# A change to a kernel

A Trainium2 kernel in raw Bass. Each change is traced through the code before it is run; then its result is given, and at the end why.

## The inputs

From the reference program:

~~~python
D_MODEL = 1024
BATCH = 1
SEQ = 256
DEPTH = 1
ATT_HEADS = 8
ATT_KV_HEADS = 2
ATT_HEAD_DIM = 64
ATT_GROUP = ATT_HEADS // ATT_KV_HEADS
WINDOW = 128
ATT_BLOCK = 128
RET_HEADS = 4
RET_KEY_DIM = 128
RET_VAL_DIM = 256
RET_CHUNK = 128
D_FF = -(-8 * D_MODEL // (3 * 256)) * 256
EPS = 1e-6
ATT_Q_W = ATT_HEADS * ATT_HEAD_DIM
ATT_KV_W = ATT_KV_HEADS * ATT_HEAD_DIM
RET_QK_W = RET_HEADS * RET_KEY_DIM
RET_V_W = RET_HEADS * RET_VAL_DIM
IN_WIDTHS = (ATT_Q_W, ATT_KV_W, ATT_KV_W, RET_QK_W, RET_QK_W, RET_V_W, RET_V_W, D_MODEL, D_MODEL)
D_IN = sum(IN_WIDTHS)
CHUNK = 64
MIX_A_WIDTH = D_MODEL // 2
MIX_B_WIDTH = D_MODEL - MIX_A_WIDTH
A_GROUPS = 8
A_GROUP_DIM = MIX_A_WIDTH // A_GROUPS
A_BLOCK = 128
B_HEADS = 8
B_HEAD_DIM = MIX_B_WIDTH // B_HEADS
B_LEFT_CHUNKS = 8
B_BAND = (B_LEFT_CHUNKS + 1) * CHUNK
REL_CLIP = 128
PEER_HEADS = 8
PEER_NKEYS = 128
PEER_EXPERTS = PEER_NKEYS * PEER_NKEYS
PEER_QDIM = 256
PEER_HALF = PEER_QDIM // 2
PEER_TOPK = 16
def setup_inputs(seed=0):
    out = dict(first_inputs(seed))
    for name, value in second_inputs(seed + 1).items():
        if name != "x":
            out[name + "_2"] = value
    return out
def setup_inputs(seed=0):
    import zlib
    import numpy as np
    out = dict(_drawn_inputs(seed))
    spreads = {}
    factors = {'norm_mix': 3.041,
     'att_sinks': 9.862,
     'ret_gn_gain': 6.869,
     'norm_ffn': 3.694,
     'ln_mix_g_2': 3.991,
     'gmlp_norm_g_2': 20.04,
     'q_norm_g_2': 8.0,
     'k_norm_g_2': 8.0,
     'rel_bias_2': 22.477,
     'ln_ffn_g_2': 64.0,
     'gmlp_b_s_2': 3.485}
    for name, (base, spread) in spreads.items():
        noise = np.random.default_rng([zlib.crc32(name.encode()), seed]).standard_normal(out[name].shape)
        drawn = base * np.exp(spread * noise) if base else spread * noise
        out[name] = __import__('jax').numpy.asarray(drawn.astype(out[name].dtype))
    for name, factor in factors.items():
        out[name] = (out[name] * factor).astype(out[name].dtype)
    return out
~~~

## The kernel

This version passes the check below. Parts that the changes do not touch are left out, as marked.

~~~python
import math
from contextlib import ExitStack
# ... lines 3 to 10 stand in the diff
    ALU, ACT, AX = mybir.AluOpType, mybir.ActivationFunctionType, mybir.AxisListType
    ds = bass.ds
    P = 128
    S, D = x.shape[1], x.shape[2]
    TB = S // P
    KD = D // P
    EPS = 1e-6
    MASKED = -1e30
    HEADS, KV_HEADS, HD = 8, 2, 64
    GROUP = HEADS // KV_HEADS
    RH, RK, RV = 4, 128, 256
    FF = w_gate.shape[2]
    IN2 = w_in_2.shape[2]
    HALF = D // 2
    NKEYS, TOPK, PEER_HEADS = 128, 16, 8
    HP = 2 * PEER_HEADS
    REL = rel_bias_2.shape[2]
    CHUNK = 512
# ... lines 29 to 33 left out
    RET_SCALE = RK ** -0.5
    HD_SCALE = HD ** -0.5
    C_IN, C_ATT, C_RET, C_OUT, C_FF, C_DOWN, C_IN2, C_OUT2, C_QUERY, C_END = 0, 12, 14, 16, 18, 29, 40, 45, 47, 51
# ... lines 37 to 39 left out
        at, first = 0, {}
# ... lines 41 to 44 left out
    TR = numbered(("q_att", 2), ("k_att", 1), ("ret_qk", 4), ("p_att", 6),
                  ("ret", 4), ("merged", 4), ("norm2", 4), ("ff", 11), ("norm3", 4),
                  ("qk_band", 4), ("p_0", 2), ("p_1a", 2), ("mixed_10", 1), ("mixed_00", 1), ("p_1b", 2), ("norm4_00", 1), ("mixed_01", 1),
                  ("norm4_10", 1), ("first_q", 1), ("mixed_11", 1), ("norm4_01", 1), ("second_q", 1), ("norm4_11", 1),
                  ("q_0_1", 1), ("q_1", 2), ("q_2", 2), ("q_3", 2))
# ... lines 50 to 55 left out
    RS = numbered(("norm1", 1), ("ret", 1), ("norm2", 2), ("final", 2), ("band", 1), ("gate", 1), ("norm4", 2))
    NORM = numbered(("norm2", 1), ("norm3", 1), ("norm4", 1))
    HEAD_Q = CHUNK // 2
    M_SECOND = C_OUT2 + 1
    RIGHT_FILLED, LEFT_FILLED = C_OUT2 + 1, C_OUT2 + 2
    FILLED_FIRST, FILLED_SECOND = C_OUT2 + 3, C_OUT2 + 4
    FREED_OUT2 = [(C_OUT2 + 1) // 2 + 1, C_OUT2 // 2 + 1]
    FREED_SECOND = [FREED_OUT2[1] + 2, FREED_OUT2[1] + 1]
# ... lines 64 to 70 stand in the diff
    ROWS = PEER_HEADS * TOPK
    APART = TOPK - 2
    WARM = 16
    ctx = ExitStack()
    with ctx:
        def sb(name, shape, dt=f32):
            return ctx.enter_context(nc.sbuf_tensor(name, shape, dt))
        def sem(name):
            return ctx.enter_context(nc.semaphore(name))
        RAW, BIG, ARENA = 4 * 2048, TB * IN1 + 512, 12288
        AT_RAW = 0
        AT_BIG = AT_RAW + RAW
# ... lines 83 to 89 left out
        def at(name, offset, shape, dt=f32):
            return nc.alloc_sbuf_tensor_at(name, shape, dt, offset=slab_at + 4 * offset)
        x_sb = sb("x_sb", [P, TB, D])
        hT = [sb("hT_hi", [P, KD, S], f32r), sb("hT_lo", [P, KD, S], f32r)]
        gains_xT = sb("gains_xT", [P, G_COLS + TB * D])
        gains = gains_xT[:, 0:G_COLS]
        xn = gains_xT[:, G_COLS:G_COLS + TB * D].rearrange("p (b d) -> p b d", b=TB)
# ... lines 97 to 100 left out
        query_hi_at = at("query_hi", AT_RAW + 4096, [P, 4, 2, CHUNK], f32r)
        late_raw = at("late_raw", AT_LATE, [P, 4, 2, CHUNK])
        uv_at = [AT_BIG + 2 * D * i for i in range(4)] + [AT_ARENA + 8192, AT_SPARE, AT_BIG + 10240, AT_ARENA + 2048]
# ... lines 104 to 111 stand in the diff
        gate_row = at("gate_row", AT_BIG + 11264, [P, HALF])
        junk = at("junk", AT_ARENA, [P, 8, CHUNK])
# ... lines 114 to 117 left out
        ret_qk = at("ret_qk", AT_ARENA + 8704, [P, RH, 2, S])
# ... lines 119 to 151 left out
        ss = sb("ss", [P, 32])
        var = sb("var", [P, 32])
        sd = sb("sd", [P, 32])
        rstd = sb("rstd", [P, 32])
        newton = sb("newton", [P, 32])
        mx = sb("mx", [P, TB, HEADS])
# ... lines 158 to 165 stand in the diff
        cand = at("cand", T + 512, [P, TOPK * TOPK])
        cand_rest = at("cand_rest", T + 768, [P, TOPK * TOPK])
        hit = at("hit", T + 1024, [P, TOPK, TOPK])
        expert = [at(f"expert{i}", T + 1280 + TOPK * i, [P, TOPK], u32) for i in range(2)]
        diag = [at(f"diag{i}", T + 1536 + 128 * i, [P, P]) for i in range(4)]
        tk_top = sb("tk_top", [P, 2, TOPK])
        tk_ix = sb("tk_ix", [P, 2, TOPK], u32)
        tk_ixf = sb("tk_ixf", [P, 2, TOPK])
        best = [sb(f"best{i}", [P, TOPK]) for i in range(2)]
        pos = sb("pos", [P, TOPK], u32)
        pos_ij = sb("pos_ij", [P, 2, TOPK], u32)
        pos_f = sb("pos_f", [P, 2, TOPK])
        picked = sb("picked", [P, 2, TOPK])
        eidx_f = sb("eidx_f", [P, TOPK])
        neg_best = [sb(f"neg_best{i}", [P, 1]) for i in range(2)]
        g_exp = [sb(f"g_exp{i}", [P, TOPK]) for i in range(2)]
# ... lines 182 to 196 stand in the diff
        hi_ready, lo_ready = sem("hi_ready"), sem("lo_ready")
        out2_hi_ready, out2_lo_ready = sem("out2_hi_ready"), sem("out2_lo_ready")
        first_hi_ready, first_lo_ready = sem("first_hi_ready"), sem("first_lo_ready")
        third_landed, fourth_landed = [sem(f"third_landed{q}") for q in range(4)], [sem(f"fourth_landed{q}") for q in range(4)]
        w_used = sem("w_used")
        g_filled = [sem("g_filled0"), sem("g_filled1")]
        g_free = [sem(f"g_free{i}") for i in range(4)]
        tr_hi = sem("tr_hi")
        tr_filled = sem("tr_filled")
        tr_out = [sem("tr_out0"), sem("tr_out1")]
        mm_filled = sem("mm_filled")
# ... lines 208 to 214 stand in the diff
        sink_ready = sem("sink_ready")
        ret_kd_ready, ret_qd_ready, ret_ready = sem("ret_kd_ready"), sem("ret_qd_ready"), sem("ret_ready")
        merged_ready, ff_silu_ready = sem("merged_ready"), sem("ff_silu_ready")
        gate_v_ready, gated_ready, qk_normed = sem("gate_v_ready"), sem("gated_ready"), sem("qk_normed")
        rel_filled, rel_stored, rel_loaded = sem("rel_filled"), sem("rel_stored"), sem("rel_loaded")
        expert_ready, best_ready, gexp_done = sem("expert_ready"), sem("best_ready"), sem("gexp_done")
        row_free, row_dotted = sem("row_free"), sem("row_dotted")
        row_landed = [sem(f"row_landed{i}") for i in range(RING)]
        keys_landed = sem("keys_landed")
        v_landed = [sem("v_landed0"), sem("v_landed1")]
        half_added = sem("half_added")
        soft_ready, gelu_done, wgt_done, diag_ready = sem("soft_ready"), sem("gelu_done"), sem("wgt_done"), sem("diag_ready")
        out_ready, stored = sem("out_ready"), sem("stored")
        dve_held, pool_held = sem("dve_held"), sem("pool_held")
        dve_step, pool_step = sem("dve_step"), sem("pool_step")
        class Steps:
            def __init__(self, engine, own):
                self.engine, self.own, self.n = engine, own, 0
            def put(self, ins):
                ins.then_inc(self.own, 1)
                self.n = self.n + 1
            def settle(self):
                self.engine.wait_ge(self.own, self.n)
            def link(self, ins):
                self.put(ins)
                self.settle()
# ... lines 241 to 267 left out
        def _(sp):
            def load_x(b):
                sp.dma_start(x_sb[:, b, :], x[0, b * P:(b + 1) * P, :]).then_inc(x_landed[b], 16)
            def load_xt(piece, k, n):
                cols = slice(G_COLS + k * S if k else 0, G_COLS + (k + n) * S)
# ... lines 273 to 290 left out
            def load_ff(c, par, at):
                for half in range(2):
                    half_free(c, half)
                    dst = raw[:, par, half, :].rearrange("p (k n) -> p k n", k=KD // 2)
# ... lines 295 to 353 left out
            sp.dma_start(out[0, 0:P, :], xn[:, 0, :]).then_inc(stored, 16)
            for i, n in enumerate((1, 0)):
                sp.wait_ge(out_ready, i + 2)
                sp.dma_start(out[0, P:2 * P, n * CHUNK:(n + 1) * CHUNK], xn[:, 1, n * CHUNK:(n + 1) * CHUNK]).then_inc(stored, 16)
            sp.wait_ge(stored, 16 * 3)
        @block.gpsimd
        def _(pool):
# ... lines 361 to 375 left out
            pool.dma_start(rel_ext[:, 127:127 + REL], rel_bias_2[0]).then_inc(rel_loaded, 16)
            pool.dma_start(sinks[:], att_sinks[0].partition_broadcast(P)).then_inc(sinks_landed, 16)
            pool.wait_ge(decay_made, RH)
            nc.gpsimd.affine_select(out=decay_t[:], in_=decay_t[:], compare_op=ALU.is_ge, fill=0.0, base=0,
                                    pattern=[[0, RH], [1, P]], channel_multiplier=-1).then_inc(decay_masked, 1)
            pool.wait_ge(rel_filled, 1)
            pool.dma_start(rel_dram[:], rel_ext[:]).then_inc(rel_stored, 16)
# ... lines 383 to 391 stand in the diff
            LAST = TB * PEER_HEADS - 1
            def gather(k, par, width=2 * D):
                nc.gpsimd.indirect_dma_start(
                    out=uv_ring[k % RING][:, 0:width], out_offset=None, in_=peer_uv,
                    in_offset=bass.IndirectOffsetOnAxis(ap=expert[par][:, k:k + 1], axis=0),
# ... lines 397 to 428 left out
        def _(act):
# ... lines 430 to 444 left out
            def squares(b, half, spill=None):
                cols = slice(half * CHUNK, (half + 1) * CHUNK)
# ... lines 447 to 460 left out
            def tile_out(c, par, b, dst, func=ACT.Copy, scale=1.0, width=CHUNK):
                act.wait_ge(g_filled[b], c + 1)
                nc.scalar.activation(dst, gemm[2 * par + b][:, 0:width], func, scale=scale).then_inc(g_free[2 * par + b], 1)
            def pairs_out(c, par, dst, scale):
                for b in range(TB):
                    act.wait_ge(g_filled[b], c + 1)
                    nc.scalar.activation(dst(b).rearrange("p (i g d) -> p g i d", i=PAIRS, g=2),
                                         gemm[2 * par + b][:].rearrange("p (g i d) -> p g i d", g=2, i=PAIRS), ACT.Copy,
                                         scale=scale(b)).then_inc(g_free[2 * par + b], 1)
# ... lines 470 to 477 left out
            def tr_out_copy(n, dst, rows=P, scale=1.0, tiles=4):
                act.wait_ge(tr_filled, n + 1)
                nc.scalar.activation(dst, trb[n % 2][0:rows, :].rearrange("p (k t) -> p k t", k=tiles), ACT.Copy, scale=scale).then_inc(tr_out[n % 2], 1)
            def mm_out_copy(n, dst):
                act.wait_ge(mm_filled, n + 1)
                nc.scalar.activation(dst, mmb[n % 2][:], ACT.Copy).then_inc(mm_out[n % 2], 1)
            def hi_columns(name, jobs=range(4), dst=hT[0], gain=None):
                for n in jobs:
                    half, b = job_of(name, n)
                    t = TR[name] + n
                    act.wait_ge(tr_filled, t + 1)
                    if gain is None:
                        nc.scalar.activation(dst[:, 4 * half:4 * half + 4, b * P:(b + 1) * P],
                                             trb[t % 2][:].rearrange("p (k t) -> p k t", k=4), ACT.Copy).then_inc(tr_hi, 1)
                    else:
                        for k in range(4):
# ... lines 494 to 512 stand in the diff
            for q in range(4):
                if q < 3:
                    act.wait_ge(xt_landed[q], 16)
                for k in (2 * q, 2 * q + 1):
                    nc.scalar.activation(hT[0][:, k, :], xT[:, k, :], ACT.Copy, scale=gains[:, G_MIX + k:G_MIX + k + 1]).then_inc(xt_hi, 1)
# ... lines 518 to 529 left out
            for h in range(RH):
                nc.scalar.activation(decay_q[:, h, :], q_pos[:], ACT.Exp, scale=log_decay[h])
                nc.scalar.activation(decay_k[:, h:h + 1], k_age[:], ACT.Exp, scale=log_decay[h])
                nc.scalar.activation(decay_t[:, h, :], age[:], ACT.Exp, scale=log_decay[h]).then_inc(decay_made, 1)
# ... lines 534 to 553 left out
            for b in range(TB):
# ... lines 555 to 557 left out
                nc.scalar.activation(attT[0][:, :, b * P:(b + 1) * P], mmb[m % 2][:].rearrange("p (k t) -> p k t", k=4), ACT.Copy).then_inc(tr_hi, 1)
# ... lines 559 to 578 left out
            hi_columns("merged", (0, 1))
            hi_at(16)
            hi_columns("merged", (2, 3))
            hi_at(17)
# ... lines 583 to 589 stand in the diff
                    act.wait_ge(g_filled[b], c + 1)
                    nc.scalar.activation(ff_silu[:, par, b, :], gemm[2 * par + b][:, 0:256], ACT.Silu,
                                         scale=scales[:, SC_FFN + b:SC_FFN + b + 1]).then_inc(ff_silu_ready, 1)
            def ff_hi(f, par):
                p = (TR["ff"] + par) % 2
                act.wait_ge(tr_filled, f + (TR["ff"] + 1))
                nc.scalar.activation(ffT[0][:, ds(f * 2, 2), :].rearrange("p k t -> p (k t)"), trb[p][:], ACT.Copy).then_inc(tr_hi, 1)
# ... lines 597 to 619 left out
            def squares_of(b, half, at, ready, count):
                act.wait_ge(ready, count)
                nc.scalar.activation(junk[:, at + 2 * b + half, :], x_sb[:, b, half * CHUNK:(half + 1) * CHUNK], ACT.Square,
                                     scale=D ** -0.5, accum_out=ss[:, at + 2 * b + half:at + 2 * b + half + 1]).then_inc(squared, 1)
            def root_at(at, job):
# ... lines 625 to 633 stand in the diff
            root_at(0, RS["final"])
            hi_at(C_IN2 + 1, quarters=(0,))
# ... lines 636 to 654 left out
            for b in range(TB):
                act.wait_ge(g_free[b], (C_IN2 + 2) // 2 + 1)
                nc.scalar.activation(xn[:, b, 0:HALF], proj2[:, b, HALF:D], ACT.Square, accum_out=ss[:, b:b + 1]).then_inc(squared, 1)
# ... lines 658 to 680 left out
            def query_hi(n, quarters):
                for q in quarters:
# ... lines 683 to 692 left out
                    nc.scalar.activation(query_main(0, n, q), query_raw(n, q, QUERY_COLS[n]), ACT.Copy).then_inc(hi_ready, 1)
# ... lines 694 to 705 left out
            one_hi_columns("mixed_00", 0, 0)
# ... lines 707 to 710 left out
            nc.scalar.preload_act_table(ACT.Sqrt)
            out2_main_hi(3)
# ... lines 713 to 723 stand in the diff
                return scales[:, SC_PEER + b:SC_PEER + b + 1]
            def first_query():
                scaled("norm4", 1)
                act.wait_ge(g_filled[0], FILLED_FIRST)
                nc.scalar.activation(neg_dist[:], gemm[2][:, 0:HEAD_Q], ACT.Copy, scale=query_scale(0)).then_inc(g_free[2], 1)
                t = TR["first_q"]
                act.wait_ge(tr_filled, t + 1)
                for i, turned in enumerate((age, q_pos)):
                    ins = nc.scalar.activation(turned[:], trb[t % 2][:, i * P:(i + 1) * P], ACT.Copy)
                ins.then_inc(tr_out[t % 2], 1)
                m = MM["first_s"]
                act.wait_ge(mm_filled, m + 1)
                nc.scalar.activation(tk_work[:], mmb[m % 2][:, 0:2 * P], ACT.Copy).then_inc(mm_out[m % 2], 1)
            def second_out():
                act.wait_ge(g_filled[0], FILLED_SECOND)
                nc.scalar.activation(qp[:, 0, HEAD_Q:CHUNK], gemm[2][:, HEAD_Q:CHUNK], ACT.Copy, scale=query_scale(0)).then_inc(g_free[2], 1)
            def second_columns():
                t = TR["second_q"]
                act.wait_ge(tr_filled, t + 1)
                nc.scalar.activation(qpT[:, 2:4, 0:P], trb[t % 2][:, 0:2 * P].rearrange("p (k t) -> p k t", k=2), ACT.Copy).then_inc(tr_out[t % 2], 1)
            def second_scores():
                m = MM["second_s"]
                act.wait_ge(mm_filled, m + 1)
                nc.scalar.activation(peer_sc[:, 1, :], mmb[m % 2][:, 0:2 * P], ACT.Copy).then_inc(mm_out[m % 2], 1)
            def queries_out(n, b):
                scaled("norm4", b + 1)
                act.wait_ge(g_filled[b], FILLED_SECOND + n)
                nc.scalar.activation(qp[:, b, :], gemm[2 + b][:], ACT.Copy, scale=query_scale(b)).then_inc(g_free[2 + b], 1)
# ... lines 752 to 764 left out
            one_hi_columns("mixed_11", 1, 1)
            query_hi(0, range(4))
            second_out()
# ... lines 768 to 779 stand in the diff
            def weigh(n, par, b, exp_next=True, after={}):
                act.wait_ge(soft_ready, n + 1)
                for k in range(TOPK):
# ... lines 783 to 785 left out
                    nc.scalar.activation(hid_g[par][:, k:k + 1], hid[par][:, k:k + 1], ACT.Gelu_apprx_tanh,
                                         scale=scales[:, SC_PEER + b:SC_PEER + b + 1]).then_inc(gelu_done, 1)
                    act.wait_ge(gelu_done, n * TOPK + (k + 1))
                    nc.scalar.activation(wgt[par][:, k:k + 1], hid_g[par][:, k:k + 1], ACT.Copy, scale=g_soft[par][:, k:k + 1]).then_inc(wgt_done, 1)
                    act.wait_ge(wgt_done, n * TOPK + (k + 1))
                    act.wait_ge(row_free, n * TOPK + (RING + k - 3))
                    nc.scalar.activation(diag[k % 4][:], ident[:], ACT.Copy, scale=wgt[par][:, k:k + 1]).then_inc(diag_ready, 1)
# ... lines 793 to 818 left out
        def _(dve):
            me = Steps(dve, dve_step)
            V = nc.vector
            def lo(prev, par, n=1024, quarters=range(4)):
                for q in quarters:
                    dve.wait_ge(hi_ready, prev * 4 + (q + 5) if prev is not None else q + 1)
                    V.tensor_tensor(w_split[1][:, q, 0:n], raw[:, par, q // 2, (q % 2) * n:(q % 2 + 1) * n],
                                    w_split[0][:, q, 0:n].bitcast(f32), ALU.subtract).then_inc(lo_ready, 1)
            def lo_at(c, **kw):
                lo(c - 1, c % 2, **kw)
            def lo_columns(name, jobs=range(4), gain=None):
                for n in jobs:
                    half, b = job_of(name, n)
                    t = TR[name] + n
                    dve.wait_ge(tr_hi, SPLIT[name] + n + 1)
                    if gain is None:
                        V.tensor_tensor(hT[1][:, 4 * half:4 * half + 4, b * P:(b + 1) * P], trb[t % 2][:].rearrange("p (k t) -> p k t", k=4),
                                        hT[0][:, 4 * half:4 * half + 4, b * P:(b + 1) * P].bitcast(f32), ALU.subtract).then_inc(tr_out[t % 2], 1)
                    else:
                        for k in range(4):
                            g = gain + 4 * half + k
                            ins = V.scalar_tensor_tensor(out=hT[1][:, 4 * half + k, b * P:(b + 1) * P], in0=trb[t % 2][:, k * P:(k + 1) * P],
# ... lines 841 to 850 stand in the diff
                dve.wait_ge(tr_filled, n + 1)
                V.tensor_copy(dst, src).then_inc(tr_out[n % 2], 1)
            def inverse_root(at, width, job, dst=None, done=None):
                dve.wait_ge(sd_ready, job + 1)
                r, t, v = rstd[:, at:at + width], newton[:, at:at + width], var[:, at:at + width]
                me.link(V.reciprocal(r, sd[:, at:at + width]))
# ... lines 857 to 862 left out
                ins = V.tensor_tensor(r if dst is None else dst, r, t, ALU.mult)
                if done is None:
                    me.link(ins)
                else:
                    ins.then_inc(done, 1)
            def both_variances(at, eps=EPS):
                return V.scalar_tensor_tensor(out=var[:, at // 2:at // 2 + TB], in0=ss[:, at:at + 2 * TB:2], scalar=eps, in1=ss[:, at + 1:at + 2 * TB:2],
                                              op0=ALU.add, op1=ALU.add)
# ... lines 871 to 879 stand in the diff
                    V.scalar_tensor_tensor(out=hT[1][:, k, :], in0=xT[:, k, :], scalar=gains[:, G_MIX + k:G_MIX + k + 1],
                                           in1=hT[0][:, k, :].bitcast(f32), op0=ALU.mult, op1=ALU.subtract).then_inc(xt_split, 1)
# ... lines 882 to 885 left out
            inverse_root(0, TB, RS["norm1"], dst=scales[:, SC_MIX:SC_MIX + TB])
# ... lines 887 to 909 left out
            def alibi_scores(jobs):
                for n in jobs:
# ... lines 912 to 914 left out
                    for h in range(hn):
                        ins = V.scalar_tensor_tensor(out=probs_of[b][:, h0 + h, :], in0=neg_dist[:, 2 * P - w:2 * P], scalar=slopes[h0 + h],
# ... lines 917 to 933 left out
            for b in range(TB):
                ins = V.tensor_tensor(sink_e[:, b, :], sinks[:], mx[:, b, :], ALU.subtract)
# ... lines 936 to 957 left out
            for h in range(RH):
# ... lines 959 to 962 left out
                for c in range(TB):
                    ins = V.scalar_tensor_tensor(out=ret_s[:, h, c, :], in0=mmb[m % 2][:, c * P:(c + 1) * P], scalar=RET_SCALE,
# ... lines 965 to 1031 left out
            def residual(c, n, tiles=range(TB), scale=None):
                p = c % 2
                for b in tiles:
                    dve.wait_ge(g_filled[b], c + 1)
                    xs = x_sb[:, b, n * CHUNK:(n + 1) * CHUNK]
                    if scale is None:
                        ins = V.tensor_tensor(xs, gemm[2 * p + b][:], xs, ALU.add)
# ... lines 1039 to 1067 stand in the diff
                    V.scalar_tensor_tensor(out=ff_rows[:, par, b, :], in0=gemm[2 * par + b][:, 256:512], scalar=scales[:, SC_FFN + b:SC_FFN + b + 1],
                                           in1=ff_silu[:, par, b, :], op0=ALU.mult, op1=ALU.mult).then_inc(g_free[2 * par + b], 1)
            def ff_lo(f, par):
                p = (TR["ff"] + par) % 2
                dve.wait_ge(tr_hi, f + (SPLIT["ff"] + 1))
                V.tensor_tensor(ffT[1][:, ds(f * 2, 2), :].rearrange("p k t -> p (k t)"), trb[p][:],
                                ffT[0][:, ds(f * 2, 2), :].rearrange("p k t -> p (k t)").bitcast(f32), ALU.subtract).then_inc(tr_out[p], 1)
# ... lines 1075 to 1088 left out
            ff_lo(10, 0)
            with dve.Fori(0, 4) as i:
# ... lines 1091 to 1098 stand in the diff
                dve.wait_ge(g_filled[b], C_IN2)
# ... lines 1100 to 1119 stand in the diff
                times_gain(b)
            lo_at(C_IN2 + 1, quarters=(0,))
            first, v, s2 = scales[:, SC_FINAL:SC_FINAL + TB], var[:, 2:2 + TB], newton[:, 4:4 + TB]
            inverse_root(0, TB, RS["final"], dst=first)
            lo_at(C_IN2 + 1, quarters=(1,))
            dve.wait_ge(squared, SQUARES["final"] + 8)
            me.link(V.tensor_tensor(s2, ss[:, 4:8:2], ss[:, 5:8:2], ALU.add))
# ... lines 1127 to 1145 left out
            def query_band(b):
                t = TR["qk_band"] + 2 * b
                dve.wait_ge(tr_filled, t + 1)
# ... lines 1149 to 1191 left out
            def gate_out(n):
                m = MM["gate"] + n
                dve.wait_ge(mm_filled, MM["gate"] + 2)
                for b in range(TB):
                    ins = V.tensor_tensor(proj2[:, b, HALF + 4 * n * HD:HALF + 4 * (n + 1) * HD].rearrange("p (g c) -> p g c", g=4),
# ... lines 1197 to 1200 left out
                    else:
                        ins.then_inc(mm_out[m % 2], 1)
            def gated(b):
# ... lines 1204 to 1206 left out
                V.tensor_tensor(proj2[:, b, 0:HALF], proj2[:, b, 0:HALF], proj2[:, b, HALF:D], ALU.mult).then_inc(gated_ready, 1)
            def out2_lo(quarters):
                for q in quarters:
                    dve.wait_ge(out2_hi_ready, q + 1)
                    V.tensor_tensor(out2_split[1][q][:], raw[:, 1, q // 2, (q % 2) * 1024:(q % 2 + 1) * 1024],
                                    out2_split[0][q][:].bitcast(f32), ALU.subtract).then_inc(out2_lo_ready, 1)
            def out2_main_lo(q):
                lo(C_OUT2 - 1, 0, quarters=(q,))
            def first_lo(quarters):
                for q in quarters:
                    dve.wait_ge(first_hi_ready, q + 1)
                    V.tensor_tensor(first_split[1][q][:], query_raw(0, q, FIRST_COLS), first_split[0][q][:].bitcast(f32),
                                    ALU.subtract).then_inc(first_lo_ready, 1)
            def out2_row(b, half):
                c = C_OUT2 + half
# ... lines 1222 to 1229 stand in the diff
                dve.wait_ge(hi_ready, 4 * (M_SECOND + n) + q + 1)
                if n == 1 and q < 3:
                    dve.wait_ge(w_used, 3 * M_SECOND + q + 1)
                elif n == 1:
                    dve.wait_ge(g_filled[1], FILLED_SECOND)
                V.tensor_tensor(query_main(1, n, q), query_raw(n, q, QUERY_COLS[n]), query_main(0, n, q).bitcast(f32), ALU.subtract).then_inc(lo_ready, 1)
# ... lines 1236 to 1242 left out
            one_lo_columns("mixed_10", 1, 0)
            out2_main_lo(0)
            one_lo_columns("mixed_00", 0, 0)
            out2_main_lo(1)
            out2_main_lo(2)
            gated(1)
# ... lines 1249 to 1260 stand in the diff
            def settled():
                me.settle()
                dve.sem_inc(dve_held, 1)
            def selection(n, par, scores=()):
                halves = [slice(a * P, (a + 1) * P) for a in range(2)]
# ... lines 1266 to 1332 left out
            def both_halves(eight):
                values = tk_rest if eight else tk_work
                halves = [slice(a * P, (a + 1) * P) for a in range(2)]
                cols = slice(8 * eight, 8 * eight + 8)
# ... lines 1337 to 1399 left out
            def first_tile_out():
                dve.wait_ge(row_free, RING + ROWS)
                for n in range(2):
                    cols = slice(n * CHUNK, (n + 1) * CHUNK)
                    ins = V.tensor_tensor(xn[:, 0, cols], gemm[n][:], x_sb[:, 0, cols], ALU.add)
                    if n == 0:
                        me.put(ins)
                ins.then_inc(out_ready, 1)
            def last_tile_out():
# ... lines 1409 to 1416 left out
                V.scalar_tensor_tensor(out=xn[:, 1, CHUNK:D], **weighed(APART + 1)).then_inc(out_ready, 1)
                dve.wait_ge(half_added, 1)
                V.tensor_tensor(xn[:, 1, 0:CHUNK], gemm[2][:], x_sb[:, 1, 0:CHUNK], ALU.add).then_inc(out_ready, 1)
# ... lines 1420 to 1424 left out
            one_lo_columns("mixed_11", 1, 1)
            first_eight()
            for q in range(4):
                query_lo(0, q)
            whole_grid()
# ... lines 1430 to 1438 stand in the diff
            for n in range(PEER_HEADS):
                steps = me.n
# ... lines 1441 to 1452 left out
        def _(pe):
            def tr_bank(n):
                if n >= 2:
                    pe.wait_ge(tr_out[n % 2], n // 2)
# ... lines 1457 to 1461 left out
            def tr_ready(n):
                pe.wait_ge(tr_out[n % 2], n // 2 + 1)
            def mm_ready(n):
                pe.wait_ge(mm_out[n % 2], n // 2 + 1)
            def turn(n, sources, rows=P):
                bank = tr_bank(n)
                for i, src in enumerate(sources):
                    last = nc.tensor.transpose(bank[0:rows, i * P:i * P + src.shape[0]], src, ident[0:src.shape[0], 0:src.shape[0]])
                last.then_inc(tr_filled, 1)
            def three(bank, act_k, w, b, first, last):
                cols = slice(b * P, (b + 1) * P)
# ... lines 1473 to 1475 left out
            def done(q, b, ins):
                if q == 3:
                    ins.then_inc(g_filled[b], 1)
                elif b == TB - 1:
                    ins.then_inc(w_used, 1)
# ... lines 1481 to 1498 left out
            def columns(name, source, jobs):
                for n in jobs:
                    half, b = job_of(name, n)
                    rows = source(n, half, b)
                    turn(TR[name] + n, [rows[:, i * P:(i + 1) * P] for i in range(4)])
            def columns_ready(name):
                def wait(q, b):
# ... lines 1506 to 1515 stand in the diff
            pe.wait_ge(ident_made, 1)
            for n in range(WARM):
                nc.tensor.matmul(trb[0][:, 0:P], ident[:], ident[:], start=True, stop=True)
# ... lines 1519 to 1626 left out
            product_at(C_OUT + 1, by_tile=True, before={(2, 1): norm_columns("norm2", 0)})
# ... lines 1628 to 1638 left out
            product_at(C_FF, by_tile=True, ready=columns_ready("norm2"), before={(3, 0): norm_columns("norm2", 1)})
# ... lines 1640 to 1666 left out
            product_at(C_IN2, by_tile=True, ready=columns_ready("norm3"), before={(0, 0): norm_columns("norm3", 0), (2, 0): norm_columns("norm3", 1)})
# ... lines 1668 to 1707 left out
            def mixed_columns(half, b):
                if half == 0:
                    pe.wait_ge(gated_ready, b + 1)
                else:
# ... lines 1712 to 1719 stand in the diff
                (3, 1): lambda: turn_band_probs((4, 5))})
            def steps(bank, w, q, b, ks=(0, 1)):
                for j in ks:
                    last = three(bank, [a[:, 2 * q + j, :] for a in hT], [w(i, q, j) for i in range(2)], b, q == 0 and j == 0, q == 3 and j == 1)
                return last
            def filled(q, b, ins):
                if q == 3:
                    ins.then_inc(g_filled[b], 1)
# ... lines 1728 to 1734 left out
            def out2_b(q, b):
                pe.wait_ge(lo_ready, 4 * C_OUT2 + q + 1)
# ... lines 1737 to 1840 left out
                pe.wait_ge(g_free[2 + b], FREED_SECOND[b] + 3)
            add_rows(1, 0, begin=True, rows=RING)
# ... lines 1843 to 1850 stand in the diff
    import concourse.bacc as bacc
    from concourse.bass_utils import run_bass_kernel_spmd
    laid = dict(inputs)
    laid["peer_keys_t"] = np.asarray(inputs["peer_sub_keys_2"])[0].reshape(16, 128, 128).transpose(2, 0, 1)
    laid["peer_uv"] = np.concatenate([np.asarray(inputs["peer_u_2"])[0], np.asarray(inputs["peer_v_2"])[0]], axis=1)
# ... lines 1856 to 1864 stand in the diff
        a = np.ascontiguousarray(laid[name])
        arrays[f"in_{name}"] = a
        args.append(nc.dram_tensor(f"in_{name}", a.shape, mybir.dt.from_np(a.dtype), kind="ExternalInput").ap())
    out = nc.dram_tensor("out", inputs["x"].shape, mybir.dt.float32, kind="ExternalOutput").ap()
# ... lines 1869 to 1871 left out
~~~

## The check

Each version is built for the chip and then run in the instruction-level simulator with its race detector on. The run must end, and the outputs must be finite and agree with the reference within bounds. A version can fail by a data race, a semaphore race, a deadlock, NaN or inf, wrong values, a read of memory that it has not written, or a refusal by the build. The simulator fills memory that was never written with NaN and refuses most reads of bytes that still belong to an earlier tile.

## Change 1, to the kernel above

~~~diff
--- before.py
+++ after.py
@@ -3,8 +3,8 @@
 import concourse.bass as bass
 from concourse import mybir
 def two_block_kernel(
-    nc, x, x_t, w_in, att_sinks, w_att_o, w_ret_o, w_out, norm_ffn, w_gate, w_up, w_down,
-    final_norm, ln_mix_g_2, w_in_2, gmlp_norm_g_2, gmlp_ws_t, rel_bias_2,
+    nc, x, x_t, w_in, att_sinks, w_att_o, w_ret_o, w_out, w_gate, w_up, w_down,
+    final_norm, w_in_2, gmlp_norm_g_2, gmlp_ws_t, rel_bias_2,
     w_out_2, ln_ffn_g_2, peer_w_query_2, peer_keys_t, peer_uv, out,
 ):
     f32, f32r, u32 = mybir.dt.float32, mybir.dt.float32r, mybir.dt.uint32
@@ -64,7 +64,7 @@
     SCORE_JOBS = [(0, 0, 4), (0, 4, 4), (1, 0, 2), (1, 4, 2), (1, 2, 2), (1, 6, 2)]
     PAIRS = HEADS // 2
     PROBS_AT = {(b, h0 + h): 4 * n + h * (b + 1) for n, (b, h0, hn) in enumerate(SCORE_JOBS) for h in range(hn)}
-    G_RET, G_BS, G_Q, G_K, G_MIX, G_COLS = 0, 8, 16, 17, 18, 32
+    G_RET, G_BS, G_Q, G_K, G_MIX, G_FFN, G_MIX2, G_FINAL, G_PEER, G_COLS = 0, 8, 16, 17, 18, 26, 34, 42, 50, 58
     SC_MIX, SC_AQ, SC_FFN, SC_FINAL, SC_IN2, SC_PEER, SC_COLS = 0, 2, 4, 6, 8, 10, 12
     SCALES = numbered(("norm1", 1), ("norm2", 2), ("final", 1), ("norm4", 2))
     RING = 8
@@ -104,8 +104,6 @@
         uv_ring = [at(f"uv_ring{i}", uv_at[i], [P, 2 * D]) for i in range(RING)]
         proj = at("proj", AT_BIG, [P, TB, IN1])
         proj2 = at("proj2", AT_BIG, [P, TB, IN2])
-        ffn_row = at("ffn_row", AT_BIG + 2048, [P, D])
-        mix2_row = at("mix2_row", AT_BIG + 3072, [P, D])
         rel_toep = at("rel_toep", AT_BIG + TB * IN2, [P, HEADS, 256])
         final_row = at("final_row", AT_BIG + 7168, [P, D])
         peer_row = at("peer_row", AT_BIG + 10240, [P, D])
@@ -158,8 +156,9 @@
         neg_mx = sb("neg_mx", [P, TB, HEADS])
         sink_e = sb("sink_e", [P, TB, HEADS])
         den = sb("den", [P, TB, HEADS])
-        bn = sb("bn", [P, TB * RH, 6])
-        mv = sb("mv", [P, TB * RH, 2])
+        small = sb("small", [P, 4 * TOPK])
+        bn = small[:, 0:6 * TB * RH].rearrange("p (n s) -> p n s", s=6)
+        mv = small[:, 6 * TB * RH:8 * TB * RH].rearrange("p (n s) -> p n s", s=2)
         T = AT_BIG + 8192
         tk_work = at("tk_work", T, [P, 2 * P])
         tk_rest = at("tk_rest", T + 256, [P, 2 * P])
@@ -182,15 +181,15 @@
         g_sum = [sb(f"g_sum{i}", [P, 1]) for i in range(2)]
         g_inv = sb("g_inv", [P, 1])
         g_soft = [sb(f"g_soft{i}", [P, TOPK]) for i in range(2)]
-        hid = [sb(f"hid{i}", [P, TOPK]) for i in range(2)]
-        hid_g = [sb(f"hid_g{i}", [P, TOPK]) for i in range(2)]
+        hid = [small[:, i * TOPK:(i + 1) * TOPK] for i in range(2)]
+        hid_g = [small[:, (2 + i) * TOPK:(3 + i) * TOPK] for i in range(2)]
         wgt = [sb(f"wgt{i}", [P, TOPK]) for i in range(2)]
         gemm = [ctx.enter_context(nc.psum_tensor(f"gemm{i}", [P, CHUNK], f32)) for i in range(4)]
         trb = [ctx.enter_context(nc.psum_tensor(f"trb{i}", [P, CHUNK], f32)) for i in range(2)]
         mmb = [ctx.enter_context(nc.psum_tensor(f"mmb{i}", [P, CHUNK], f32)) for i in range(2)]
         x_landed, ident_made = [sem("x_landed0"), sem("x_landed1")], sem("ident_made")
         aux_landed, sinks_landed = sem("aux_landed"), sem("sinks_landed")
-        ffn_landed, late_landed = sem("ffn_landed"), sem("late_landed")
+        late_landed = sem("late_landed")
         xt_landed, w_first = [sem(f"xt_landed{i}") for i in range(3)], [sem("w_first0"), sem("w_first1")]
         xt_hi, xt_split, scale_ready, ws_masked = sem("xt_hi"), sem("xt_split"), sem("scale_ready"), sem("ws_masked")
         w_landed = [[sem(f"w_landed{p}{h}") for h in range(2)] for p in range(2)]
@@ -208,7 +207,6 @@
         mm_out = [sem("mm_out0"), sem("mm_out1")]
         consts_made, decay_made, decay_masked = sem("consts_made"), sem("decay_made"), sem("decay_masked")
         var_ready, sd_ready = sem("var_ready"), sem("sd_ready")
-        normed = sem("normed")
         squared = sem("squared")
         final_ready = sem("final_ready")
         max_ready, exp_done, probs_ready = sem("max_ready"), sem("exp_done"), sem("probs_ready")
@@ -383,9 +381,8 @@
             pool.wait_ge(rel_stored, 16)
             pool.wait_ge(tr_filled, TR["merged"] + 4)
             pool.dma_start(ws_t[:], gmlp_ws_t).then_inc(aux_landed, 16)
-            pool.dma_start(ffn_row[:], norm_ffn[0].partition_broadcast(P)).then_inc(ffn_landed, 16)
             pool.dma_start(rel_toep[:], bass.AP(tensor=rel_dram, offset=P, ap=[[1, P], [512, HEADS], [1, 256]])).then_inc(late_landed, 16)
-            for dst, src in ((final_row, final_norm), (mix2_row, ln_mix_g_2[0]), (gate_row, gmlp_norm_g_2[0]), (peer_row, ln_ffn_g_2[0])):
+            for dst, src in ((final_row, final_norm), (gate_row, gmlp_norm_g_2[0]), (peer_row, ln_ffn_g_2[0])):
                 pool.dma_start(dst[:], src.partition_broadcast(P)).then_inc(late_landed, 16)
             pool.wait_ge(qk_normed, TB)
             pool.dma_start(keys_t[:], peer_keys_t).then_inc(keys_landed, 16)
@@ -494,19 +491,25 @@
                             ins = nc.scalar.activation(dst[:, 4 * half + k, b * P:(b + 1) * P], trb[t % 2][:, k * P:(k + 1) * P], ACT.Copy,
                                                        scale=gains[:, gain + 4 * half + k:gain + 4 * half + k + 1])
                         ins.then_inc(tr_hi, 1)
-            def one_hi_columns(name, half, b):
+            def one_hi_columns(name, half, b, gain=None):
                 t = TR[name]
                 act.wait_ge(tr_filled, t + 1)
-                nc.scalar.activation(hT[0][:, 4 * half:4 * half + 4, b * P:(b + 1) * P], trb[t % 2][:].rearrange("p (k t) -> p k t", k=4),
-                                     ACT.Copy).then_inc(tr_hi, 1)
-            def norm_behind(name, c):
+                if gain is None:
+                    nc.scalar.activation(hT[0][:, 4 * half:4 * half + 4, b * P:(b + 1) * P], trb[t % 2][:].rearrange("p (k t) -> p k t", k=4),
+                                         ACT.Copy).then_inc(tr_hi, 1)
+                else:
+                    for k in range(4):
+                        ins = nc.scalar.activation(hT[0][:, 4 * half + k, b * P:(b + 1) * P], trb[t % 2][:, k * P:(k + 1) * P], ACT.Copy,
+                                                   scale=gains[:, gain + 4 * half + k:gain + 4 * half + k + 1])
+                    ins.then_inc(tr_hi, 1)
+            def norm_behind(name, c, gain):
                 residual_in(c, 0)
                 hi_at(c + 1, quarters=(0, 1))
-                hi_columns(name, (0, 1))
+                hi_columns(name, (0, 1), gain=gain)
                 hi_at(c + 1, quarters=(2, 3))
                 squares(0, 1)
                 residual_in(c, 1)
-                hi_columns(name, (2, 3))
+                hi_columns(name, (2, 3), gain=gain)
                 root_of(name, 0)
                 squares(1, 1)
                 root_of(name, 1)
@@ -583,7 +586,7 @@
             for b in range(TB):
                 residual_in(C_OUT, b)
                 squares(b, 0)
-            norm_behind("norm2", C_OUT + 1)
+            norm_behind("norm2", C_OUT + 1, G_FFN)
             nc.scalar.preload_act_table(ACT.Silu)
             def ff_gate(c, par):
                 for b in range(TB):
@@ -625,9 +628,9 @@
                 act.wait_ge(var_ready, job + 1)
                 nc.scalar.activation(sd[:, at:at + TB], var[:, at:at + TB], ACT.Sqrt).then_inc(sd_ready, 1)
             hi_at(C_IN2, quarters=(0, 1))
-            hi_columns("norm3", (0, 1))
+            hi_columns("norm3", (0, 1), gain=G_MIX2)
             hi_at(C_IN2, quarters=(2, 3))
-            hi_columns("norm3", (2, 3))
+            hi_columns("norm3", (2, 3), gain=G_MIX2)
             for b in range(TB):
                 for half in range(2):
                     squares_of(b, half, 0, g_free[2 * half + b], (C_IN2 - 2 + half) // 2 + 1)
@@ -713,11 +716,11 @@
             first_hi((0, 1))
             residual_in(C_OUT2, 0)
             squares(0, 0)
-            one_hi_columns("norm4_00", 0, 0)
+            one_hi_columns("norm4_00", 0, 0, G_PEER)
             first_hi((2, 3))
             residual_in(C_OUT2 + 1, 0)
             squares(0, 1)
-            one_hi_columns("norm4_10", 1, 0)
+            one_hi_columns("norm4_10", 1, 0, G_PEER)
             root_of("norm4", 0)
             one_hi_columns("mixed_01", 0, 1)
             def query_scale(b):
@@ -768,12 +771,12 @@
             residual_in(C_OUT2, 1)
             act.wait_ge(squared, SQUARES["norm4"] + 2)
             squares(1, 0, 4)
-            one_hi_columns("norm4_01", 0, 1)
+            one_hi_columns("norm4_01", 0, 1, G_PEER)
             second_columns()
             residual_in(C_OUT2 + 1, 1)
             squares(1, 1, 5)
             best_exp(0, 0)
-            one_hi_columns("norm4_11", 1, 1)
+            one_hi_columns("norm4_11", 1, 1, G_PEER)
             second_scores()
             root_of("norm4", 1)
             nc.scalar.preload_act_table(ACT.Gelu_apprx_tanh)
@@ -841,10 +844,17 @@
                                                          scalar=gains[:, g:g + 1], in1=hT[0][:, 4 * half + k, b * P:(b + 1) * P].bitcast(f32),
                                                          op0=ALU.mult, op1=ALU.subtract)
                         ins.then_inc(tr_out[t % 2], 1)
-            def one_lo_columns(name, half, b):
+            def one_lo_columns(name, half, b, gain=None):
                 t = TR[name]
                 dve.wait_ge(tr_hi, SPLIT[name] + 1)
                 cols = slice(b * P, (b + 1) * P)
+                if gain is not None:
+                    for k in range(4):
+                        g = gain + 4 * half + k
+                        ins = V.scalar_tensor_tensor(out=hT[1][:, 4 * half + k, cols], in0=trb[t % 2][:, k * P:(k + 1) * P], scalar=gains[:, g:g + 1],
+                                                     in1=hT[0][:, 4 * half + k, cols].bitcast(f32), op0=ALU.mult, op1=ALU.subtract)
+                    ins.then_inc(tr_out[t % 2], 1)
+                    return
                 V.tensor_tensor(hT[1][:, 4 * half:4 * half + 4, cols], trb[t % 2][:].rearrange("p (k t) -> p k t", k=4),
                                 hT[0][:, 4 * half:4 * half + 4, cols].bitcast(f32), ALU.subtract).then_inc(tr_out[t % 2], 1)
             def copy_out_tr(n, dst, src):
@@ -871,9 +881,8 @@
             def variance(name, b):
                 dve.wait_ge(squared, SQUARES[name] + (4 if b else 2 if name == "norm4" else 3))
                 V.tensor_scalar(var[:, b:b + 1], ss[:, 2 * b:2 * b + 1], ss[:, 2 * b + 1:2 * b + 2], EPS, ALU.add, ALU.add).then_inc(var_ready, 1)
-            def gained(b, half, row):
-                cols = slice(half * CHUNK, (half + 1) * CHUNK)
-                V.tensor_tensor(xn[:, b, cols], x_sb[:, b, cols], row[:, cols], ALU.mult).then_inc(normed, 1)
+            def gained(b):
+                me.put(V.tensor_tensor(xn[:, b, :], x_sb[:, b, :], peer_row[:], ALU.mult))
             for q in range(4):
                 for k in (2 * q, 2 * q + 1):
                     dve.wait_ge(xt_hi, k + 1)
@@ -1039,29 +1048,20 @@
                     else:
                         ins = V.scalar_tensor_tensor(out=xs, in0=xs, scalar=scales[:, scale + b:scale + b + 1], in1=gemm[2 * p + b][:], op0=ALU.mult, op1=ALU.add)
                     ins.then_inc(g_free[2 * p + b], 1)
-            def norm_behind(name, c, row, at, scale=None):
-                dve.wait_ge(g_free[2 * (1 - c % 2)], (c - 1) // 2 + 1)
-                gained(0, 0, row)
+            def norm_behind(name, c, gain, at, scale=None):
                 residual(c, 1, (0,), scale)
-                dve.wait_ge(g_free[2 * (c % 2)], c // 2 + 1)
-                gained(0, 1, row)
                 lo_at(c + 1, quarters=(0, 1))
-                lo_columns(name, (0, 1))
-                dve.wait_ge(g_free[2 * (1 - c % 2) + 1], (c - 1) // 2 + 1)
+                lo_columns(name, (0, 1), gain=gain)
                 lo_at(c + 1, quarters=(2, 3))
-                gained(1, 0, row)
                 residual(c, 1, (1,), scale)
-                dve.wait_ge(g_free[2 * (c % 2) + 1], c // 2 + 1)
-                gained(1, 1, row)
-                lo_columns(name, (2, 3))
+                lo_columns(name, (2, 3), gain=gain)
                 variance(name, 0)
                 inverse_root(0, 1, RS[name], dst=scales[:, at:at + 1], done=scale_ready)
                 variance(name, 1)
                 inverse_root(1, 1, RS[name] + 1, dst=scales[:, at + 1:at + 2], done=scale_ready)
             lo_at(C_OUT + 1)
             residual(C_OUT, 0)
-            dve.wait_ge(ffn_landed, 16)
-            norm_behind("norm2", C_OUT + 1, ffn_row, SC_FFN)
+            norm_behind("norm2", C_OUT + 1, G_FFN, SC_FFN)
             def ff_up(c, par):
                 for b in range(TB):
                     dve.wait_ge(ff_silu_ready, (c - C_FF) * 2 + (b + 1))
@@ -1091,8 +1091,8 @@
                 for j in range(2):
                     lo(i * 2 + (C_DOWN + 1 + j), (C_DOWN + 2 + j) % 2, n=512)
             lo_at(C_DOWN + 10, n=512)
-            dve.wait_ge(late_landed, 5 * 16)
-            me.link(V.tensor_tensor(mix2_row[:], mix2_row[:], final_row[:], ALU.mult))
+            dve.wait_ge(late_landed, 4 * 16)
+            me.link(V.tensor_tensor(gains[:, G_MIX2:G_MIX2 + KD], gains[:, G_MIX2:G_MIX2 + KD], gains[:, G_FINAL:G_FINAL + KD], ALU.mult))
             dve.wait_ge(aux_landed, 16)
             V.memset(ws_t[64:P, :, 0:64], 0.0).then_inc(ws_masked, 1)
             def down_in(b):
@@ -1100,20 +1100,18 @@
                 for n in range(2):
                     xs = x_sb[:, b, n * CHUNK:(n + 1) * CHUNK]
                     V.tensor_tensor(xs, gemm[2 * n + b][:], xs, ALU.add).then_inc(g_free[2 * n + b], len([c for c in range(C_DOWN, C_IN2) if c % 2 == n]))
-                for n in range(2):
-                    dve.wait_ge(g_free[2 * n + b], (C_IN2 - 2 + n) // 2 + 1)
-                    gained(b, n, mix2_row)
             def times_gain(b):
+                dve.wait_ge(tr_filled, TR["norm3"] + 2 * b + 2)
                 for n in range(2):
                     cols = slice(n * CHUNK, (n + 1) * CHUNK)
                     V.tensor_tensor(x_sb[:, b, cols], x_sb[:, b, cols], final_row[:, cols], ALU.mult).then_inc(final_ready, 1)
             down_in(0)
             lo_at(C_IN2, quarters=(0,))
-            lo_columns("norm3", (0, 1))
+            lo_columns("norm3", (0, 1), gain=G_MIX2)
             lo_at(C_IN2, quarters=(1,))
             down_in(1)
             lo_at(C_IN2, quarters=(2, 3))
-            lo_columns("norm3", (2, 3))
+            lo_columns("norm3", (2, 3), gain=G_MIX2)
             dve.wait_ge(squared, SQUARES["final"] + 4)
             both_variances(0).then_inc(var_ready, 1)
             for b in range(TB):
@@ -1222,8 +1220,6 @@
                 if b == 1:
                     dve.wait_ge(g_filled[b], LEFT_FILLED)
                 residual(c, half, (b,), scale=SC_FINAL)
-                dve.wait_ge(g_free[2 * (c % 2) + b], c // 2 + 1)
-                gained(b, half, peer_row)
             def peer_scale(b):
                 inverse_root(b, 1, RS["norm4"] + b, dst=scales[:, SC_PEER + b:SC_PEER + b + 1], done=scale_ready)
             def query_lo(n, q):
@@ -1249,12 +1245,13 @@
             out2_main_lo(3)
             first_lo((0, 1))
             out2_row(0, 0)
-            one_lo_columns("norm4_00", 0, 0)
+            one_lo_columns("norm4_00", 0, 0, G_PEER)
             first_lo((2, 3))
             out2_row(0, 1)
             variance("norm4", 0)
-            one_lo_columns("norm4_10", 1, 0)
+            one_lo_columns("norm4_10", 1, 0, G_PEER)
             peer_scale(0)
+            gained(0)
             one_lo_columns("mixed_01", 0, 1)
             band_out(1)
             dve.sem_inc(row_free, RING)
@@ -1430,9 +1427,10 @@
             out2_row(1, 0)
             out2_row(1, 1)
             second_eight()
-            one_lo_columns("norm4_01", 0, 1)
+            one_lo_columns("norm4_01", 0, 1, G_PEER)
             experts_of(0, 8, TOPK)
-            one_lo_columns("norm4_11", 1, 1)
+            one_lo_columns("norm4_11", 1, 1, G_PEER)
+            gained(1)
             variance("norm4", 1)
             late_scores = {0: scored(MM["second_s"]), 1: scored(MM["s_1"]), 3: scored(MM["s_2"]), 5: scored(MM["s_3"]), 7: scored(MM["s_3"] + 1)}
             remainders = {0: {4 + 2 * q: (1, q) for q in range(4)}, 1: {9 + 2 * q: (2, q) for q in range(4)}, 3: {9 + 2 * q: (3, q) for q in range(4)}}
@@ -1506,10 +1504,11 @@
                     if q % 2 == 0:
                         tr_ready(TR[name] + [n for n in range(4) if job_of(name, n) == (q // 2, b)][0])
                 return wait
+            last_of = {"norm2": C_OUT, "norm3": C_IN2 - 2}
             def norm_columns(name, b):
                 def rows(n, half, b):
-                    pe.wait_ge(normed, 4 * NORM[name] + n + 1)
-                    return xn[:, b, half * CHUNK:(half + 1) * CHUNK]
+                    pe.wait_ge(g_free[2 * half + b], (last_of[name] + half) // 2 + 1)
+                    return x_sb[:, b, half * CHUNK:(half + 1) * CHUNK]
                 return lambda: columns(name, rows, (2 * b, 2 * b + 1))
             def first_columns(q, b):
                 pe.wait_ge(xt_split, 2 * q + 2)
@@ -1712,8 +1711,9 @@
                     mm_ready(MM[f"o_band_{b}"])
                 turn(TR[f"mixed_{half}{b}"], [proj2[:, b, D * half + i * P:D * half + (i + 1) * P] for i in range(4)])
             def norm4_columns(half, b):
-                pe.wait_ge(normed, 4 * NORM["norm4"] + 2 * b + half + 1)
-                turn(TR[f"norm4_{half}{b}"], [xn[:, b, half * CHUNK + i * P:half * CHUNK + (i + 1) * P] for i in range(4)])
+                c = C_OUT2 + half
+                pe.wait_ge(g_free[2 * (c % 2) + b], c // 2 + 1)
+                turn(TR[f"norm4_{half}{b}"], [x_sb[:, b, half * CHUNK + i * P:half * CHUNK + (i + 1) * P] for i in range(4)])
             product_at(C_IN2 + 4, by_tile=True, before={
                 (0, 0): lambda: score_band((4, 5)), (1, 0): lambda: turn_band_probs((0, 1)), (3, 0): lambda: band_values(0),
                 (0, 1): lambda: (gate(), turn_band_probs((2, 3))), (1, 1): lambda: mixed_columns(1, 0), (2, 1): lambda: mixed_columns(0, 0),
@@ -1843,8 +1843,8 @@
             with pe.Fori(0, 2 * PEER_HEADS - 2) as i:
                 add_rows(1, i, rows=RING, at=RING)
             add_rows(1, 0, end=True, first=RING, rows=RING, at=ROWS - RING)
-NAMES = ["x", "x_t", "w_in", "att_sinks", "w_att_o", "w_ret_o", "w_out", "norm_ffn", "w_gate", "w_up", "w_down",
-         "final_norm", "ln_mix_g_2", "w_in_2", "gmlp_norm_g_2", "gmlp_ws_t", "rel_bias_2",
+NAMES = ["x", "x_t", "w_in", "att_sinks", "w_att_o", "w_ret_o", "w_out", "w_gate", "w_up", "w_down",
+         "final_norm", "w_in_2", "gmlp_norm_g_2", "gmlp_ws_t", "rel_bias_2",
          "w_out_2", "ln_ffn_g_2", "peer_w_query_2", "peer_keys_t", "peer_uv"]
 def kernel(**inputs):
     import numpy as np
@@ -1856,9 +1856,9 @@
     laid["gmlp_ws_t"] = np.asarray(inputs["gmlp_w_s_2"])[0].transpose(2, 0, 1)
     head_gains = [np.tile(np.asarray(inputs[name]), (1, 2)) for name in ("q_norm_g_2", "k_norm_g_2")]
     gain_cols = np.concatenate([np.asarray(inputs["ret_gn_gain"]).reshape(8, 128), np.asarray(inputs["gmlp_b_s_2"])[0], *head_gains,
-                                np.asarray(inputs["norm_mix"]).reshape(8, 128)], axis=0).T
+                                *[np.asarray(inputs[name]).reshape(8, 128) for name in ("norm_mix", "norm_ffn", "ln_mix_g_2", "final_norm", "ln_ffn_g_2")]], axis=0).T
     x_t = np.asarray(inputs["x"])[0].reshape(256, 8, 128).transpose(2, 1, 0).reshape(128, 2048)
-    laid["x_t"] = np.concatenate([np.pad(gain_cols, ((0, 0), (0, 6))), x_t], axis=1)
+    laid["x_t"] = np.concatenate([gain_cols, x_t], axis=1)
     nc = bacc.Bacc("TRN2", target_bir_lowering=False, num_devices=1, dynamic_dma_scratch_size=4096)
     arrays, args = {}, []
     for name in NAMES:
~~~

### Trace

1. Hunks in order.
- Parameters and NAMES drop norm_ffn and ln_mix_g_2.
- G_COLS goes from 32 to 58, with G_FFN 26, G_MIX2 34, G_FINAL 42, G_PEER 50.
- ffn_row and mix2_row go away. peer_row stays at AT_BIG+10240.
- bn, mv, hid and hid_g become views of small.
- Semaphores ffn_landed and normed go. The pool issues two fewer row DMAs.
- ACT hi_columns, one_hi_columns and norm_behind take a gain column. The DVE lo versions do too.
- gained(b, half, row) becomes gained(b), which writes xn[:, b, :] from x_sb and peer_row.
- DVE norm_behind, down_in and out2_row lose their gained calls and the g_free waits with them.
- times_gain gains a tr_filled wait. late_landed goes from 80 to 64.
- gained(0) comes after peer_scale(0). gained(1) comes after `one_lo_columns("norm4_11", 1, 1, G_PEER)`.
- PE norm_columns and norm4_columns wait on g_free and transpose x_sb.
- The host packs 58 gain columns before x_t.

2. Host layout: 8 (ret) + 8 (b_s) + 1 + 1 + 5·8 = 58 rows before the transpose. norm_mix is at 18, norm_ffn 26, ln_mix 34, final 42, ln_ffn 50. Padding is gone, so the width is 58+2048, which matches gains_xT. load_xt starts at column 0 for k = 0, so all 58 columns arrive with the first piece. Column gain+4*half+k on partition p is feature 128*(4*half+k)+p, which is the transposed layout.

3. Views of small: bn takes 6·8 = 48 columns and mv takes 16, total 64 = 4·TOPK. hid takes 0:32 and hid_g 32:64. Do the lifetimes meet? bn and mv carry retention-norm names and hid belongs to the PEER stage at the end. The bn and mv uses are left out. The visible order puts the second block up to that PEER stage between them, so no overlap is shown.

4. late_landed: rel_toep plus final_row, gate_row and peer_row is 4 DMAs, 64. The wait `late_landed, 4 * 16` needs them all. The full count for every DMA means all data landed, so that holds.

5. norm2 on PE: last_of is 16. Half 0 waits g_free[b] >= 9 and half 1 waits g_free[2+b] >= 17//2+1 = 9. residual(16) frees bank b and residual(17) bank 2+b, each as the ninth release. For tile 0, DVE runs residual(C_OUT, 0), then residual(c, 1, (0,)), before lo_columns needs the transposes. PE places norm_columns("norm2", 0) at (2, 1), after tile 0 of a by-tile product, so its bank can be filled first. No cycle appears.

6. norm3: down_in releases 5 for n=0 (30 to 38 even) and 6 for n=1 (29 to 39 odd). PE waits 38//2+1 = 20 and 39//2+1 = 20; these are the complete counts. Is the product G_MIX2·G_FINAL visible to ACT? DVE links it before down_in, down_in raises g_free, PE transposes, and ACT waits tr_filled. It is ordered.

7. Could times_gain overwrite x_sb under PE? It waits tr_filled >= TR["norm3"]+2b+2, so both halves of tile b are turned. ACT squares are covered by the earlier squared wait for 4. Both lo_columns for norm3 precede it, so the turns can progress. This hazard was created by the change and is closed there.

8. norm4 on PE: c=45 uses bank 2+b with count 23; c=46 uses bank b with count 24. These are the counts the removed DVE waits used. The gain path is `in0=trb, scalar=gains, in1=hT[0]`: one PSUM tensor and SBUF operands, legal on VectorE.

9. gained(0) reads x_sb[0]. peer_scale(0) waits sd_ready, which depends on ACT squares behind both g_free waits. gained(1) follows norm4_01 and norm4_11 lo columns, whose tr_hi chain passes PE's g_free waits. The x_sb reads are ordered. me.put counts the write, so a later settle covers xn before the dots.

10. Lifetime of peer_row, the other operand of gained. It occupies AT_BIG+10240 to +11264. uv_at[6] is AT_BIG+10240, 2048 words, so uv_ring[6] contains peer_row and gate_row whole. gather(6) writes there by indirect DMA. What makes that gather wait until gained(1) has read peer_row?

11. One candidate is row_free. DVE does `dve.sem_inc(row_free, RING)` right after band_out(1), long before gained(1). Eight first rows are therefore granted already, slot 6 included. That credit protects nothing of tile 1.

12. Another candidate is expert_ready. In the earlier version, gained(1, 0, peer_row) and gained(1, 1, peer_row) ran inside out2_row(1, 0) and out2_row(1, 1), before second_eight() and `experts_of(0, 8, TOPK)`. Indices published after them could order the gather. Now DVE runs out2_row(1,0), out2_row(1,1), second_eight(), lo norm4_01, experts_of(0, 8, TOPK), lo norm4_11, and only then gained(1). The call covers indices 8 to 15, so indices 0 to 7, with k=6 among them, come no later. The last expert publication of this head now precedes the peer_row read.

13. Could the pool have another guard? normed is deleted, so no remaining line can use it. A wait on tr_filled for norm4_11, or on g_free for the counts 23 and 24 of step 8, or on squared, would finish before gained(1), because none depends on it. An increment on gained(1) itself or on a later DVE compute instruction, such as var_ready for tile 1 or scale_ready, would cover it. Pool lines 397 to 428 are left out, so this is not decided in print. The printed credit and expert order do not cover it.

14. Effect: the gather may land u rows over peer_row while DVE multiplies by it. The DMA uses its own SBUF ports and nothing on DVE's queue holds it back. The same read against gather(7) is not involved, as slot 7 lies in the arena. gained(0) is safe: it comes before the row_free grant in DVE order, although its completion rests on later settles.

15. Weighing: gain columns, counts, the norm3 overwrite and the aliases close. The one opened lifetime is peer_row, read by gained(1) after the expert indices and ring credits are published, inside uv_ring[6]. The forecast is a data race between gather(6) and that DVE read. The doubt is a pool wait in the omitted lines.

Verdict before the run: it fails with a data race (chance of passing: 38 in 100).

### Result

The version failed with a data race.

~~~text
RaceCondition: Single-core race (core 0)
WRITE(uv_ring6_60) without proper synchronization with prior op READ(peer_row_66) which is DVE instruction #559, but this WRITE is only synchronized with DVE instructions through #558. The current op is SDMA packets on SWDGE queue 0 (qPoolDynamic) engines 0,1,2,3,4,5,6,7,8,9,10,11,12,13,14,15 (#15 on engine 0).
Prior Instruction I-4244 : DVE TensorTensor out=[dt.float32@gains_xT_set+1082:[[2106, 128], [1, 1024]]] in=[dt.float32@x_sb_set+1024:[[2048, 128], [1, 1024]], dt.float32@peer_row_66_set:[[1024, 128], [1, 1024]]] op=AluOpType.mult  update:S[dve_step]++1
Current Instruction I-451 :  PL DMACopy out=[dt.float32@uv_ring6_60_set:[[2048, 128], [1, 2048]]] in=[dt.float32@in_peer_uv_set:[[2048, 16384], [1, 2048]], dt.uint32@expert0_113_set+6:[[16, 128], [1, 1]], R[Pool_last_index_449]] queue=qPoolDynamic mode=Copy oob_is_err=True cce_op=AluOpType.bypass single_packet=False ant_dge_precooked=False  update:S[row_landed6]+=16
~~~

## Trying a fix

Steps 10 to 13 found this fault. `uv_ring6_60` is the gather's destination, and `peer_row_66` is read by `gained(1)`, DVE #559, whose output starts at `gains_xT` element 58+1024 = 1082. The gather is ordered only through DVE #558.

~~~diff
--- before.py
+++ after.py
@@ -1427,9 +1427,11 @@
             out2_row(1, 0)
             out2_row(1, 1)
+            dve.wait_ge(g_free[3], C_OUT2 // 2 + 1)
+            dve.wait_ge(g_free[1], (C_OUT2 + 1) // 2 + 1)
+            gained(1)
             second_eight()
             one_lo_columns("norm4_01", 0, 1, G_PEER)
             experts_of(0, 8, TOPK)
             one_lo_columns("norm4_11", 1, 1, G_PEER)
-            gained(1)
             variance("norm4", 1)
             late_scores = {0: scored(MM["second_s"]), 1: scored(MM["s_1"]), 3: scored(MM["s_2"]), 5: scored(MM["s_3"]), 7: scored(MM["s_3"] + 1)}
~~~

The `peer_row` read returns to before `second_eight()`, where the earlier version finished its tile 1 reads, so the ordering through #558 covers it. The early place lacks the transpose chain that ordered `x_sb`; waits for 23 on `g_free[3]` and 24 on `g_free[1]` supply it. Both counts come from residuals already issued, so no deadlock should arise. The moved `dve_step` increment stays in `me.n`. A hidden second race remains the main doubt. Chance of passing: 85 in 100.

The patched version passed the check.

The run confirms that the early `gained(1)` and its two waits close the reported race and that no second fault shows; the patched version was not run on a chip. It is a cure and keeps the whole change. It gives up the late place: `second_eight()` and the tile 1 columns now queue behind the product. The run does not show that so early a place is needed, and the two waits were not tested apart from the move.

## Why change 1 failed

The deciding rule is that a wait for the increment on one DVE compute instruction covers the reads queued up to it and none behind it; the Trainium skill's PSUM page calls the VectorE queue strict FIFO. Before the change both tile 1 reads stood inside `out2_row`, well ahead of that point. On a chip, expert rows could replace the gains during the read, since DMA uses its own SBUF ports; how often is not known.

The trace in hindsight. The forecast was right and names the real pair. Step 10 decided it with the overlap of `uv_ring[6]` and `peer_row`; steps 12 to 15 found the late `gained(1)`. Step 14 is right about the read itself but too broad in "nothing on DVE's queue holds it back": the gather is held through the DVE instruction just before the read. Step 12 offered the expert publication as the order that was lost; the patched version puts the read ahead of both that and the norm4_11 columns, so its pass does not say which of them matters. The failing run settles the doubt of step 13: no left-out pool wait covers the read. Steps 3 and 13 rested on left-out lines. Recounted and correct: 58 columns, 64, 9 and 9, 20 and 20, 23 and 24.

To carry over. When a change moves a read of a buffer that shares bytes with a DMA ring slot, find the last instruction on the reading engine that the DMA's waits cover, and check that the moved read still comes at or before it.
